# A change to a kernel

A Trainium2 kernel in Tile. Each change is traced through the code before it is run; then its result is given, and at the end why.

## The inputs

From the reference program:

~~~python
D_MODEL = 1024
BATCH = 1
SEQ = 1024
DEPTH = 2
POOL_WINDOWS = (2, 4, 8, 16)
POOL_GROUP = D_MODEL // 8
POOL_WIDTH = POOL_GROUP * len(POOL_WINDOWS)
SSM_D_INNER = D_MODEL
SSM_HEAD_DIM = 64
SSM_HEADS = SSM_D_INNER // SSM_HEAD_DIM
SSM_GROUPS = 2
SSM_STATE = 128
SSM_CONV = 4
SSM_CHUNK = 128
SSM_CONV_DIM = SSM_D_INNER + 2 * SSM_GROUPS * SSM_STATE
EVEN_IN = POOL_WIDTH + SSM_D_INNER + SSM_CONV_DIM + SSM_HEADS
EVEN_MIX = POOL_WIDTH + SSM_D_INNER
FOX_HEADS = 8
FOX_HEAD_DIM = 64
FOX_WIDTH = FOX_HEADS * FOX_HEAD_DIM
MLA_HEADS = 8
MLA_NOPE = 64
MLA_ROPE = 32
MLA_V = 64
MLA_Q_RANK = 512
MLA_KV_RANK = 256
ROPE_THETA = 10000.0
ODD_IN = 3 * FOX_WIDTH + FOX_HEADS + MLA_Q_RANK + MLA_KV_RANK + MLA_ROPE
ODD_MIX = FOX_WIDTH + MLA_HEADS * MLA_V
ATTN_BLOCK = 128
D_FF = -(-8 * D_MODEL // (3 * 256)) * 256
DEEPNORM_ALPHA = (2 * DEPTH) ** 0.25
DEEPNORM_BETA = (8 * DEPTH) ** -0.25
N_EVEN = (DEPTH + 1) // 2
N_ODD = DEPTH // 2
LN_EPS = 1e-5
RMS_EPS = 1e-6
~~~

The reference program's inputs, by name, type and shape:

~~~text
x: float32 [1, 1024, 1024]
even_w_in: float32 [1, 1024, 3088]
pool_w: float32 [1, 4, 128, 128]
pool_scale: float32 [1, 512]
conv_w: float32 [1, 4, 1536]
conv_b: float32 [1, 1536]
dt_bias: float32 [1, 16]
a_log: float32 [1, 16]
d_skip: float32 [1, 16]
ssm_norm_w: float32 [1, 1024]
even_w_out: float32 [1, 1536, 1024]
odd_w_in: float32 [1, 1024, 2344]
fgate_b: float32 [1, 8]
q_norm_w: float32 [1, 512]
w_uq: float32 [1, 512, 768]
kv_norm_w: float32 [1, 256]
w_ukv: float32 [1, 256, 1024]
odd_w_out: float32 [1, 1024, 1024]
ffn_w_gate: float32 [2, 1024, 2816]
ffn_w_up: float32 [2, 1024, 2816]
ffn_w_down: float32 [2, 2816, 1024]
ln_mix_g: float32 [2, 1024]
ln_mix_b: float32 [2, 1024]
ln_ffn_g: float32 [2, 1024]
ln_ffn_b: float32 [2, 1024]
~~~

## The kernel

This version passes the check below. Parts that the changes do not touch are left out, as marked.

~~~python
import math
from contextlib import ExitStack
from itertools import islice
import numpy as np
import concourse.bass as bass
import concourse.tile as tile
from concourse import mybir
from concourse._compat import with_exitstack
F32 = mybir.dt.float32
F32R = mybir.dt.float32r
BF16 = mybir.dt.bfloat16
AF = mybir.ActivationFunctionType
ALU = mybir.AluOpType
AX = mybir.AxisListType
PSUM = bass.MemoryType.PSUM
P = 128
T = 1024
D = 1024
KT = D // P
NT = T // P
D_FF = 2816
NFF = D_FF // P
POOL_WINDOWS = (2, 4, 8, 16)
ALPHA = 4.0 ** 0.25
LN_EPS = 1e-5
RMS_EPS = 1e-6
BIG_NEG = -3.0e38
NCH = T // P
V_CONVW, V_CONVB, V_NORMW, V_DSKIP, V_PSCALE, V_QN, V_KVN, V_DTB, V_FGB, V_LN, V_N = (
    0, 48, 60, 68, 76, 80, 84, 86, 87, 88, 136)
C_ID, C_TRI, C_TMASK, C_SEL, C_CNT, C_ALOG, C_N = 0, 128, 256, 384, 416, 480, 496
def run_all(gen):
    for _ in gen:
        pass
def weave(chain, fill, done):
    live = True
    def pull():
        nonlocal live
        if live:
            try:
                next(fill)
            except StopIteration:
                live = False
    for want in chain:
        if isinstance(want, str):
            while want not in done:
                assert live, want
                pull()
        else:
            for _ in range(want):
                pull()
    while live:
        pull()
class Trunk:
    def __init__(self, ctx, tc, ap):
        self.tc = tc
        self.nc = tc.nc
        self.ap = ap
        self.big = ctx.enter_context(tc.tile_pool(name="big", bufs=47))
        self.cst = ctx.enter_context(tc.tile_pool(name="cst", bufs=1))
        self.sm = ctx.enter_context(tc.tile_pool(name="sm", bufs=4))
        self.pp = ctx.enter_context(tc.tile_pool(name="pp", bufs=1, space=PSUM))
        self.uid = 0
        self.turns = {}
        self.pb_tags = ("p0", "p1")
        self.pf_tags = ("p3",)
        self.odd_tags = ((("p0",), ("p1", "p3")),) * 2 + ((("p0", "p1"), ("p3",)),)
        self.one = True
        self.dt_wait = 4
        self.lead_n = 3
        self.rot_wait = 2
        self.s_at = (0, 0, 0, 0)
        self.fin = 2
        self.lead_at = (3, 7)
        self.u_at = (0, 2, 4)
        self.f_wait = 3
        self.y_from = 4
        self.dve_even = ("s1", "s3", "r1", "r3")
        self.order = "111222333qqqqkk"
        self.dve = "o"
        self.g0_at = (7, 7, 7, 7)
        self.npool = (False, False)
        self.qlp = True
        self.spread = 2
        self.ahead = 1
        self.xlag = 2
        self.tail = (3, 5)
        self.dma_ahead = 2
        self.w_fox = (0, 1, 2, 3)
        self.lag_fox, self.lag_mla = 1, 1
        self.w_lat = (2, 3, 4, 4)
        self.w_mla = (0, 1, 1, 2)
        self.constants()
    def nm(self, s):
        self.uid += 1
        return f"{s}_{self.uid}"
    def slot(self, shape=(P, 1024), dt=F32, name="b"):
        return self.big.tile(list(shape), dt, tag="big", name=self.nm(name))
    def ps(self, tag, bufs):
        return self.pp.tile([P, 1024 if tag == "pa" else 512], F32, tag=tag, name=self.nm(tag), bufs=bufs)
    def pa(self):
        return self.ps("pa", 2)
    def turn(self, tags):
        self.turns[tags] = n = self.turns.get(tags, -1) + 1
        return self.ps(tags[n % len(tags)], 1)
    def pb(self):
        return self.turn(self.pb_tags)
    def pf(self):
        return self.turn(self.pf_tags)
    def pc(self, w):
        return self.ps(("p2", "p3")[w % 2], 1)
    def small(self, shape, tag, dt=F32, bufs=4):
        return self.sm.tile(list(shape), dt, tag=tag, name=self.nm(tag), bufs=bufs)
    def constants(self):
        nc, c = self.nc, self.cst
        self.con = c.tile([P, C_N], F32, name="con")
        nc.gpsimd.dma_start(out=self.con, in_=self.ap["consts"])
        self.vec = c.tile([P, V_N], F32, name="vec")
        nc.gpsimd.dma_start(out=self.vec, in_=self.ap["vecs"])
        self.ident = self.con[:, C_ID:C_ID + P]
        self.tri = self.con[:, C_TRI:C_TRI + P]
        self.cnt = self.con[:, C_CNT:C_CNT + 64]
        self.idb = c.tile([P, P], BF16, name="idb")
        self.mskb = c.tile([P, P], BF16, name="mskb")
        self.zerob = c.tile([P, P], BF16, name="zerob")
        self.ones = c.tile([P, P], F32, name="ones")
        self.sel = c.tile([P, 24], F32R, name="sel")
    def derive(self):
        nc = self.nc
        nc.vector.tensor_copy(out=self.idb, in_=self.ident)
        nc.vector.tensor_scalar(out=self.mskb, in0=self.con[:, C_TMASK:C_TMASK + P],
                                scalar1=BIG_NEG, scalar2=None, op0=ALU.mult)
        nc.vector.memset(self.zerob, 0.0)
        nc.vector.memset(self.ones, 1.0)
        nc.vector.tensor_copy(out=self.sel, in_=self.con[:, C_SEL:C_SEL + 24])
    def hi(self, out, in_, scale=None):
        if scale is None:
            self.nc.scalar.copy(out=out, in_=in_)
        else:
            self.nc.scalar.activation(out=out, in_=in_, func=AF.Copy if isinstance(scale, float) else AF.Identity,
                                      scale=scale)
    def lo(self, out, in_, hi, scale=None, eng=None):
        eng = eng or self.nc.vector
        if scale is None:
            eng.tensor_tensor(out=out, in0=in_, in1=hi.bitcast(F32), op=ALU.subtract)
        else:
            eng.scalar_tensor_tensor(out=out, in0=in_, scalar=scale, in1=hi.bitcast(F32),
                                     op0=ALU.mult, op1=ALU.subtract)
    def split(self, src, scale=None, eng=None, cols=1024, name="s"):
        h = self.slot((P, cols), F32R, name + "h")
        l = self.slot((P, cols), F32R, name + "l")
        self.hi(h, src, scale)
        self.lo(l, src, h, scale, eng)
        return h, l
    def load_raw(self, src, cols=1024, q=None, name="w"):
        raw = self.slot((P, cols), F32, name + "r")
        (q or self.nc.sync).dma_start(out=raw, in_=src)
        return raw
    def weight(self, src, cols=1024, eng=None, q=None, name="w"):
        raw = self.load_raw(src, cols, q, name)
        return self.split(raw, cols=cols, eng=eng, name=name)
    def mm3_y(self, out, pairs):
        n = len(pairs)
        mm = self.nc.tensor.matmul
        for i, (lh, ll, rh, rl) in enumerate(pairs):
            mm(out=out, lhsT=lh, rhs=rh, start=i == 0, stop=False)
            mm(out=out, lhsT=lh, rhs=rl, start=False, stop=False)
            mm(out=out, lhsT=ll, rhs=rh, start=False, stop=i == n - 1)
            if i % 4 == 3 or i == n - 1:
                yield
    def feat(self, w, xT, half, out):
        run_all(self.feat_y(w, xT, half, out))
    def feat_y(self, w, xT, half, out):
        wh, wl = (a.rearrange("p (k f) -> p k f", f=P) for a in w)
        s = slice(half * 512, half * 512 + 512)
        yield from self.mm3_y(out, [(wh[:, k], wl[:, k], xT[k][0][:, s], xT[k][1][:, s]) for k in range(len(xT))])
    def feat2_y(self, w, xT, ps):
        for h in range(2):
            yield from self.feat_y(w, xT, h, ps[:, h * 512:(h + 1) * 512])
    def tok_mm_y(self, t, lhs, ws, ps):
        ts = slice(t * P, (t + 1) * P)
        for h in range(2):
            s = slice(h * 512, h * 512 + 512)
            yield from self.mm3_y(ps[:, s], [(lhs[k][0][:, ts], lhs[k][1][:, ts], ws[k][0][:, s], ws[k][1][:, s])
                                             for k in range(len(lhs))])
    def tok_mm(self, t, lhs, ws):
        ps = self.pa()
        run_all(self.tok_mm_y(t, lhs, ws, ps))
        return ps
    def tok_halves(self, t, lhs, ws):
        ps = self.pa()
        pieces = self.tok_mm_y(t, lhs, ws, ps)
        n = -(-len(lhs) // 4)
        for h in range(2):
            for _ in range(n):
                next(pieces)
            s = slice(h * 512, h * 512 + 512)
            yield ps[:, s], s
# ... lines 199 to 211 left out
    def ln_vecs(self, g, b):
        out = []
        for v in (g, b):
            s = self.slot(name="lnv")
            self.nc.gpsimd.dma_start(out=s, in_=v.partition_broadcast(P))
            out.append(s)
        return out
    def ln_stats(self, acc, evac):
        nc = self.nc
        st = self.small((P, 2, 6), "bnst")
        for c, s in enumerate(evac):
            nc.vector.bn_stats(out=st[:, c, :], in_=acc[:, s])
        mv = self.small((P, 2), "bnmv")
        nc.vector.bn_aggr(out=mv, in_=st)
        return mv, self.rsqrt_small(mv[:, 1:2], 1, LN_EPS)
# ... lines 227 to 251 left out
    def center(self, acc, mv, r):
        nmr = self.small((P, 1), "nmr")
        self.nc.vector.scalar_tensor_tensor(out=nmr, in0=mv[:, 0:1], scalar=-1.0, in1=r, op0=ALU.mult, op1=ALU.mult)
        self.nc.scalar.activation(out=acc, in_=acc, func=AF.Identity, scale=r, bias=nmr)
    def new_xT(self):
        return [(self.slot(dt=F32R, name="xh"), self.slot(dt=F32R, name="xl")) for _ in range(KT)]
    def finish(self, accs, gb, evac, ln=None, store=None, nxt=None):
        nc = self.nc
        if ln is None:
            gb = self.ln_vecs(*gb)
            for t in range(NT):
# ... lines 263 to 266 left out
                if t < NT - self.fin:
                    nc.scalar.mul(acc, acc, r)
                    nc.gpsimd.tensor_tensor(out=acc, in0=acc, in1=gb[1], op=ALU.add)
                    nc.sync.dma_start(out=store[t * P:(t + 1) * P, :], in_=acc)
                    continue
                for h in range(2):
                    s = slice(h * 512, h * 512 + 512)
                    nc.vector.scalar_tensor_tensor(out=acc[:, s], in0=acc[:, s], scalar=r, in1=gb[1][:, s],
                                                   op0=ALU.mult, op1=ALU.add)
                    nc.sync.dma_start(out=store[t * P:(t + 1) * P, s], in_=acc[:, s])
            return
        self.xT = xT = self.new_xT()
        for t in range(NT):
# ... lines 280 to 286 left out
            if t % 4 == 3:
                for k, _ in enumerate(self.make_xT(accs, t // 4, xT, ln)):
                    if t == 7 and k in self.lead_at:
                        next(self.lead, None)
        def late():
            v = self.ln_vecs(*gb)
            for t in range(NT):
                nc.vector.tensor_tensor(out=accs[t], in0=accs[t], in1=v[0], op=ALU.mult)
                nc.vector.tensor_tensor(out=accs[t], in0=accs[t], in1=v[1], op=ALU.add)
                if store is not None:
                    nc.sync.dma_start(out=store[t * P:(t + 1) * P, :], in_=accs[t])
                yield 1
        self.late = late
    def ffn(self, l, accs, ln, store, nxt=None):
        nc, ap = self.nc, self.ap
        raw, wgu = {}, {}
        def load(j):
            if j < NFF:
                raw[j] = [self.load_raw(ap["ffn_w_gate"][l, j]), self.load_raw(ap["ffn_w_up"][l, j]),
                          self.load_raw(ap["ffn_w_down"][l, j * P:(j + 1) * P, :])]
        def split_gu(j):
            if j < NFF:
                wgu[j] = [self.split(raw[j][i], eng=nc.gpsimd, name="wgu") for i in range(2)]
# ... lines 310 to 325 left out
        def down(grp, t):
            ps = self.tok_mm(t, [g[0] for g in grp], [g[1] for g in grp])
            if first[0]:
                nc.vector.scalar_tensor_tensor(out=accs[t], in0=accs[t], scalar=ALPHA, in1=ps,
                                               op0=ALU.mult, op1=ALU.add)
            else:
                nc.vector.tensor_tensor(out=accs[t], in0=accs[t], in1=ps, op=ALU.add)
        def last(t):
            for ps, s in self.tok_halves(t, [g[0] for g in pend], [g[1] for g in pend]):
                nc.vector.tensor_tensor(out=accs[t][:, s], in0=accs[t][:, s], in1=ps, op=ALU.add)
                yield s
# ... lines 337 to 348 left out
        for j in range(NFF):
            load(j + 1)
            run_all(gu(j) if j else g)
            h = hs.pop()
            if j == 0:
                run_all(self.late())
            if pend and j < NFF - self.tail[l] + 1:
                for t in range(NT):
# ... lines 357 to 359 left out
            split_gu(j + 1)
            pend.append((self.split(h, name="h"), self.split(raw.pop(j)[2], eng=nc.gpsimd if j < NFF - 1 else None, name="wd")))
        gb = (ap["ln_ffn_g"][l], ap["ln_ffn_b"][l])
        self.finish(accs, gb, last, ln, store, nxt)
    def log1p_exp(self, x, shape, sign):
# ... lines 365 to 378 left out
        return ab
    def tok_transpose(self, xb, n):
        nc = self.nc
        ps = self.pb()
        for c in range(NCH):
            nc.tensor.transpose(out=ps[:, c * n:(c + 1) * n], in_=xb[:, c * P:(c + 1) * P],
                                identity=self.ident[0:n, 0:n])
        x = self.small((P, NCH * n), "sp_x", bufs=1)
        nc.vector.tensor_copy(out=x, in_=ps[:, 0:NCH * n])
        return x
    def cum_rows(self, da, n, st=None):
# ... lines 390 to 394 left out
        if st is None:
            st = self.slot(dt=F32R, name="stk")
        tmp = self.slot(dt=F32R, name="stt")
        for q in range(2):
            ps = self.pb()
# ... lines 400 to 408 left out
    def preload(self, units, i, ws):
        raw, spl = ws
        while len(raw) < min(i + 1 + self.ahead + self.dma_ahead, len(units)):
            u = units[len(raw)]
            raw.append(self.load_raw(u[1], u[2], q=u[4] if len(u) > 4 else None) if u[1] is not None else None)
        while len(spl) < min(i + 1 + self.ahead, len(units)):
            n = len(spl)
            spl.append(self.split(raw[n], cols=units[n][2], eng=self.nc.vector if units[n][0][0] in self.dve or units[n][0] in self.dve_even else
                                  self.nc.gpsimd, name="w") if raw[n] is not None else None)
            raw[n] = None
    def units_y(self, units, done, ws, first=0):
        for i, unit in enumerate(units):
            if i < first:
                continue
            name, body = unit[0], unit[3]
            self.preload(units, i, ws)
            w, ws[1][i] = ws[1][i], None
            yield from body(w)
            done.add(name)
    def even(self, accs, scratch, nxt):
# ... lines 429 to 431 left out
        R = 80
        st = {}
        c3 = lambda a: a.rearrange("p (c l) -> p c l", l=P)
        def dt_evac(ps):
            xb = self.slot(name="xb")[0:16]
            nc.scalar.activation(out=xb, in_=ps[32:48], func=AF.Identity, bias=vec[0:16, V_DTB:V_DTB + 1])
            nc.vector.tensor_tensor(out=xb, in0=xb, in1=ps[0:16], op=ALU.add)
            st["xb"] = xb
        def dt_chain():
            x = self.tok_transpose(st.pop("xb"), 16)
            v3 = lambda a: a.rearrange("p (c h) -> p c h", h=16)
            dt = self.cst.tile([P, P], F32, name="dt")
            sp = self.log1p_exp(x, (P, P), 1)
            nc.vector.tensor_copy(out=dt, in_=sp)
            ea = self.cst.tile([P, 16], F32, name="ea")
            nc.scalar.activation(out=ea, in_=con[:, C_ALOG:C_ALOG + 16], func=AF.Exp)
            da = self.slot((P, P), name="da")
            nc.vector.scalar_tensor_tensor(out=v3(da), in0=v3(dt), scalar=-1.0,
                                           in1=ea.unsqueeze(1).to_broadcast([P, NCH, 16]), op0=ALU.mult, op1=ALU.mult)
            yield self.dt_wait
# ... lines 452 to 454 left out
            acs = self.cst.tile([P, P], F32, name="acs")
            cdec = self.cst.tile([P, P], F32, name="cdec")
            dec = self.cst.tile([P, P], F32, name="dec")
# ... lines 458 to 460 left out
            nc.scalar.activation(out=dec, in_=dec, func=AF.Exp)
            st["dt"], st["acs"], st["cdec"], st["dec"] = (v3(a) for a in (dt, acs, cdec, dec))
            st["acr"] = self.cum_rows(v3(da), 16)
        def u_body(g):
            def body(w):
                ps = self.pa()
                yield from self.feat2_y(w, xT, ps)
                u_rest(g, ps)
            return body
# ... lines 470 to 487 left out
            def body(w):
                ps = self.pa()
                yield from self.feat2_y(w, xT, ps)
                y = self.slot(name="cv")
                cw = vec[:, V_CONVW + 4 * ci:V_CONVW + 4 * ci + 4]
                nc.scalar.activation(out=y, in_=ps, func=AF.Identity, scale=cw[:, 3:4],
                                     bias=vec[:, V_CONVB + ci:V_CONVB + ci + 1])
                for sh in (1, 2, 3):
                    nc.vector.scalar_tensor_tensor(out=y[:, sh:], in0=ps[:, :T - sh], scalar=cw[:, 3 - sh:4 - sh],
                                                   in1=y[:, sh:], op0=ALU.mult, op1=ALU.add)
                nc.scalar.activation(out=y, in_=y, func=AF.Silu)
                dst[key] = y
            return body
        def z_body(t):
            def body(w):
                ps = self.pa()
                yield from self.feat2_y(w, xT, ps)
                zt[t] = self.slot(name="z")
                nc.scalar.activation(out=zt[t], in_=ps, func=AF.Silu)
            return body
# ... lines 508 to 519 left out
        def y_split(t):
            return self.split(ys.pop(t), scale=vec[:, V_NORMW + t:V_NORMW + t + 1], name="y")
        s1 = ([], [])
        yl = []
        def s1_body(i):
            def body(w):
                s1[0].append(y_split(i))
                s1[1].append(w)
                return iter(())
            return body
        def s1_mm(t):
            def body(w):
                if t >= self.y_from and 4 + len(yl) in ys:
                    yl.append(y_split(4 + len(yl)))
                ps = self.pa()
                yield from self.tok_mm_y(t, s1[0], s1[1], ps)
                accs.append(self.slot(name="acc"))
                nc.scalar.copy(out=accs[t], in_=ps)
            return body
# ... lines 539 to 543 left out
        def s2_body(i):
            def body(w):
                s2[1].append(w)
                return iter(())
            return body
        units += [(f"r{i}", wo[(8 + i) * P:(9 + i) * P, :], 1024, s2_body(i)) for i in range(4)]
        def first():
# ... lines 551 to 553 left out
            for s in halves:
                nc.sync.dma_start(out=x0[:, s], in_=ap["xT"][0:P, s])
            rawu = self.load_raw(wt[0])
            rawx = [x0] + [self.load_raw(ap["xT"][i * P:(i + 1) * P, :], name="x") for i in range(1, KT)]
# ... lines 558 to 562 left out
            self.lo(wd[:, :, 32:48], raw, wd[:, :, 0:16])
            xT.append((self.slot(dt=F32R, name="xh"), self.slot(dt=F32R, name="xl")))
            for s in halves:
                self.hi(xT[0][0][:, s], x0[:, s])
                self.lo(xT[0][1][:, s], x0[:, s], xT[0][0][:, s])
            wu = [c3(a) for a in self.split(rawu, name="w")]
            for x in rawx[1:]:
                xT.append(self.split(x, name="x"))
# ... lines 571 to 588 left out
        def filler():
            first()
            yield from self.units_y(units, done, wpre)
        def bcast(cols, s, w):
            ps = self.pc(w)
            nc.tensor.matmul(out=ps, lhsT=cols, rhs=st["acr"][0:48, s], start=True, stop=True)
            return ps
        def prep_group(g):
            Bt, cbT = c3(self.slot(name="Bt")), c3(self.slot(name="cbT"))
            for q in range(2):
                ps = self.pb()
# ... lines 600 to 603 left out
                for c in range(4):
                    cs = slice((q * 4 + c) * P, (q * 4 + c + 1) * P)
                    nc.tensor.matmul(out=ps2[:, c * P:(c + 1) * P], lhsT=B[g][:, cs], rhs=C[g][:, cs],
                                     start=True, stop=True)
                nc.scalar.copy(out=Bt[:, q * 4:q * 4 + 4], in_=c3(ps))
                nc.vector.tensor_tensor(out=cbT[:, q * 4:q * 4 + 4], in0=c3(ps2),
                                        in1=self.tri.unsqueeze(1).to_broadcast([P, 4, P]), op=ALU.mult)
            return Bt, cbT
        def chain():
            yield units[0][0]
            yield from dt_chain()
            dtk, acs, dec, cdec = st["dt"], st["acs"], st["dec"], st["cdec"]
            v4 = lambda a: a.rearrange("p c (h n) -> p c h n", n=64)
            for g in range(2):
# ... lines 618 to 620 left out
                for t in range(4 * g, 4 * g + 4):
                    h0 = 2 * t
                    yield f"x{t}"
                    yield self.xlag
                    xdt, xe, H = (c3(self.slot(name=n)) for n in ("xdt", "xe", "H"))
                    def xstep(q):
                        ps = self.pb()
                        c4 = slice(4 * q, 4 * q + 4)
                        for c in range(4):
                            nc.tensor.transpose(out=ps[:, c * P:(c + 1) * P],
                                                in_=xs[t][:, (4 * q + c) * P:(4 * q + c + 1) * P], identity=self.ident)
                        nc.vector.tensor_tensor(out=v4(xdt[:, c4]), in0=v4(c3(ps)),
                                                in1=dtk[:, c4, h0:h0 + 2].unsqueeze(3).to_broadcast([P, 4, 2, 64]),
                                                op=ALU.mult)
                        nc.gpsimd.tensor_tensor(out=v4(xe[:, c4]), in0=v4(xdt[:, c4]),
                                                in1=dec[:, c4, h0:h0 + 2].unsqueeze(3)
                                                .to_broadcast([P, 4, 2, 64]), op=ALU.mult)
                    M = []
                    def lstep(e):
                        h = 2 * t + e
                        L = self.slot(name="L")
                        l3 = c3(L)
                        for q in range(2):
                            ps = bcast(self.sel[0:48, h:h + 1].to_broadcast([48, P]),
                                       slice(q * 512, q * 512 + 512), q)
                            nc.vector.tensor_tensor(out=l3[:, q * 4:q * 4 + 4], in0=c3(ps),
                                                    in1=acs[:, q * 4:q * 4 + 4, h:h + 1]
                                                    .to_broadcast([P, 4, P]), op=ALU.subtract)
# ... lines 649 to 676 left out
                    E = self.slot(name="E")
# ... lines 678 to 707 left out
                    yield f"z{t}"
                    nc.vector.tensor_tensor(out=y, in0=y, in1=zt.pop(t), op=ALU.mult)
                    sq = self.slot(name="sq")
                    nc.scalar.activation(out=sq, in_=y, func=AF.Square)
# ... lines 712 to 718 left out
        while len(yl) < 4:
            yl.append(y_split(4 + len(yl)))
        pool_y = []
        def pool_map(g):
            df = self.slot(name="df")
            nc.sync.dma_start(out=df, in_=scratch[g * P:(g + 1) * P, :])
            pw = self.small((P, P), "pw", bufs=2)
            nc.gpsimd.dma_start(out=pw, in_=ap["pool_w"][g])
            h, l = self.slot(dt=F32R, name="ph"), self.slot(dt=F32R, name="pl")
            for q in range(2):
                s = slice(q * 512, q * 512 + 512)
                ps = self.pb()
                nc.tensor.matmul(out=ps, lhsT=pw, rhs=df[:, s], start=True, stop=True)
                sc = vec[:, V_PSCALE + g:V_PSCALE + g + 1]
                self.hi(h[:, s], ps, sc)
                self.lo(l[:, s], ps, h[:, s], sc)
            pool_y.append((h, l))
        ps = self.pc(0)
        for t in range(NT):
            nc.tensor.matmul(out=ps[:, 2 * t:2 * t + 2], lhsT=st["ssum"][:, t * P:(t + 1) * P], rhs=self.ones[:, 0:2],
                             start=True, stop=True)
        r = self.rsqrt_small(ps[:, 0:16], 16, RMS_EPS, 1.0 / D)
        for t in range(NT):
            x = self.slot(name="x")
            nc.sync.dma_start(out=x, in_=ap["x"][t * P:(t + 1) * P, :])
            rt = r[:, 2 * t:2 * t + 1]
            nc.scalar.mul(accs[t], accs[t], rt)
            nc.vector.scalar_tensor_tensor(out=accs[t], in0=x, scalar=ALPHA, in1=accs[t], op0=ALU.mult, op1=ALU.add)
            ps = self.tok_mm(t, yl, ws)
            nc.vector.scalar_tensor_tensor(out=accs[t], in0=ps, scalar=rt, in1=accs[t], op0=ALU.mult, op1=ALU.add)
            if t == 0:
                raw = [self.load_raw(wo[k * P:(k + 1) * P, :]) for k in range(4)]
            if t == 3:
                ws2 = [self.split(x, eng=nc.gpsimd, name="wo") for x in raw]
            if 2 <= t < 6:
                pool_map(t - 2)
        ws = ws2
        gb = (ap["ln_mix_g"][0], ap["ln_mix_b"][0])
        def last(t):
            for ps, s in self.tok_halves(t, pool_y, ws):
                nc.vector.tensor_tensor(out=accs[t][:, s], in0=accs[t][:, s], in1=ps, op=ALU.add)
                yield s
        self.finish(accs, gb, last, 0, None, nxt)
    def odd(self, accs, store, spill, nxt):
        nc, ap = self.nc, self.ap
        vec = self.vec
        SC_F = 0.125
        SC_M = 96.0 ** -0.5
        st = {}
        done = set()
        xT = []
        leading = [True]
        solo = [True]
        c3 = lambda a: a.rearrange("p (c l) -> p c l", l=P)
        def halves(w, src, evac):
            both = self.pa() if solo and not leading else None
            for h in range(2):
                ps = both[:, h * 512:(h + 1) * 512] if both is not None else self.pf()
                yield from self.feat_y(w, src, h, ps)
                evac(ps, slice(h * 512, h * 512 + 512))
                if h == 0 and leading:
                    yield
        def misc_body(w):
            raw = self.load_raw(ap["odd_wm"], KT * 40, name="wm").rearrange("p (k n) -> p k n", n=40)
            wm = c3(self.slot(dt=F32R, name="wm"))
            for f, d in ((raw[:, :, 0:8].unsqueeze(2).to_broadcast([P, KT, 4, 8]), slice(0, 32)),
                         (raw[:, :, 8:40], slice(64, 96))):
                lo = slice(d.start + 32, d.stop + 32)
                o, l, h = (wm[:, :, x] for x in (d, lo, d))
                if d.start == 0:
                    o, l, h = (x.rearrange("p k (a b) -> p k a b", b=8) for x in (o, l, h))
                self.hi(o, f)
                self.lo(l, f, h)
            xb = self.slot(name="xb")[0:8]
            kr, sw, t = (self.slot(name=n) for n in ("kr", "sw", "t"))
            ps = self.pa()
            for h in range(2):
                s = slice(h * 512, h * 512 + 512)
                p = ps[:, s]
                for k in range(KT):
                    for z in range(2):
                        nc.tensor.matmul(out=p, lhsT=wm[:, k], rhs=xT[k][z][:, s], start=k == z == 0,
                                         stop=k == KT - 1 and z == 1)
                    if k % 4 == 3:
                        yield
                nc.scalar.activation(out=xb[:, s], in_=p[32:40], func=AF.Identity, bias=vec[0:8, V_FGB:V_FGB + 1])
                nc.scalar.copy(out=t[64:96, s], in_=p[96:128])
                nc.vector.tensor_tensor(out=xb[:, s], in0=xb[:, s], in1=p[0:8], op=ALU.add)
                nc.vector.tensor_tensor(out=kr[64:96, s], in0=t[64:96, s], in1=p[64:96], op=ALU.add)
            st["xb"] = xb
            for a in (0, 16):
                nc.sync.dma_start(out=sw[112 - a:128 - a], in_=kr[64 + a:80 + a])
            def rotate():
                for _ in range(self.rot_wait):
                    yield
                nc.vector.tensor_tensor(out=t[64:96], in0=kr[64:96], in1=rope[64:96], op=ALU.mult)
                nc.vector.tensor_tensor(out=kr[64:96], in0=sw[96:128], in1=rope[96:128], op=ALU.mult)
                yield
                nc.vector.tensor_tensor(out=kr[64:96], in0=kr[64:96], in1=t[64:96], op=ALU.add)
                nc.vector.tensor_copy(out=krh, in_=kr[64:96])
                self.lo(krl, kr[64:96], krh)
                yield
            defer.append(rotate())
        def f_chain():
            x = self.tok_transpose(st.pop("xb"), 8)
            lf = self.log1p_exp(x, (P, 64), -1)
            yield self.f_wait
            ps = self.pb()
            nc.tensor.matmul(out=ps[:, 0:64], lhsT=self.ones, rhs=lf, start=True, stop=True)
            pre = self.small((1, 64), "pre", bufs=1)
            nc.vector.tensor_copy(out=pre, in_=ps[0:1, 0:64])
            for c in range(1, NCH - 1):
                nc.vector.tensor_tensor(out=pre[:, c * 8:(c + 1) * 8], in0=pre[:, c * 8:(c + 1) * 8],
                                        in1=pre[:, (c - 1) * 8:c * 8], op=ALU.add)
            nc.vector.tensor_tensor(out=lf[0:1, 8:64], in0=lf[0:1, 8:64], in1=pre[:, 0:56], op=ALU.add)
            st["fr"] = self.cum_rows(lf.rearrange("p (c h) -> p c h", h=8), 8, mix)
        def v_tiles(dst, vT, rows, nh, tag):
            w = 64 * nh
            per = 512 // w
            for q in range(NT // per):
                ps = self.pb()
                for c in range(per):
                    b = q * per + c
                    nc.tensor.transpose(out=ps[:, c * w:(c + 1) * w], in_=vT[rows, b * P:(b + 1) * P],
                                        identity=self.ident[rows, rows])
                for e in range(nh):
                    src = ps.rearrange("p (c e n) -> p c e n", e=nh, n=64)[:, :, e]
                    d = c3(dst[e])[:, q * per:(q + 1) * per]
                    self.hi(d[:, :, 0:64], src)
                    self.lo(d[:, :, 64:128], src, d[:, :, 0:64])
        def fox_units(p):
            def q_body(w):
                qs = [self.slot(dt=F32R, name="qs") for _ in range(2)]
                def evac(ps, s):
                    rows = [(e, slice(64 * e, 64 * e + 64), slice(64 - 64 * e, 128 - 64 * e)) for e in range(2)]
                    for e, r, o in rows:
                        self.hi(qs[e][r, s], ps[r], SC_F)
                    for e, r, o in rows:
                        self.lo(qs[e][o, s], ps[r], qs[e][r, s], SC_F)
                yield from halves(w, xT, evac)
                st["q", p] = qs
            def k_body(w):
                kh = [self.slot(dt=F32R, name="kh") for _ in range(2)]
                kl = self.slot(dt=F32R, name="kl")
                def evac(ps, s):
                    rows = [(e, slice(64 * e, 64 * e + 64), slice(64 - 64 * e, 128 - 64 * e)) for e in range(2)]
                    for e, r, o in rows:
                        self.hi(kh[e][r, s], ps[r])
                    for e, r, o in rows:
                        self.lo(kl[r, s], ps[r], kh[e][r, s])
                    for e, r, o in rows:
                        nc.vector.tensor_copy(out=kh[e][o, s], in_=kh[e][r, s])
                yield from halves(w, xT, evac)
                st["k", p] = kh, kl
            def v_body(w):
                vT = self.slot(name="vT")
                yield from halves(w, xT, lambda ps, s: nc.scalar.copy(out=vT[:, s], in_=ps))
                vv = [self.slot(dt=F32R, name="vv") for _ in range(2)]
                v_tiles(vv, vT, slice(0, P), 2, "v")
                st["v", p] = vv
# ... lines 879 to 883 left out
        def spread(gen, every):
            for n, _ in enumerate(gen):
                if defer and n % every == 0 and next(defer[0], True):
                    defer.pop(0)
                yield
        def settle():
            while defer:
                run_all(defer.pop(0))
        def latent_units(base, n, wcol, width, out, name):
            raw = []
# ... lines 894 to 898 left out
                    def evac(ps, s):
                        nc.vector.tensor_copy(out=r[:, s], in_=ps)
                        nc.scalar.activation(out=sq[:, s], in_=ps, func=AF.Square)
# ... lines 902 to 934 left out
        def mla_units(h):
            def q_body(w):
                qr = self.slot(name="qr")
                qh, ql = self.slot(dt=F32R, name="qh"), self.slot(dt=F32R, name="ql")
                def evac(ps, s):
                    nc.scalar.mul(qr[0:64, s], ps[0:64], SC_M)
                    nc.vector.scalar_tensor_tensor(out=qr[64:128, s], in0=ps[64:128], scalar=SC_M,
                                                   in1=rope[64:128, s], op0=ALU.mult, op1=ALU.mult)
                yield from halves(w, cq, evac)
                self.hi(qh, qr)
                self.lo(ql, qr, qh, eng=nc.gpsimd if self.qlp else nc.vector)
                st["mq", h] = (qh, ql)
            def kv_body(w):
                if h < 3:
                    kbuf.append((self.slot(dt=F32R, name="kh"), self.slot(dt=F32R, name="kl")))
                    for r in (64, 96):
                        nc.gpsimd.dma_start(out=kbuf[h][0][r:r + 32], in_=krh)
# ... lines 952 to 955 left out
                vT = self.slot(name="vT")
                vv = [self.slot(dt=F32R, name="vv")]
                def evac(ps, s):
                    self.hi(kh[0:64, s], ps[0:64])
                    nc.scalar.copy(out=vT[64:128, s], in_=ps[64:128])
                    self.lo(kl[0:64, s], ps[0:64], kh[0:64, s])
# ... lines 962 to 964 left out
            def body(w):
                if h == 0:
                    settle()
                yield from q_body([a[:, 0:512] for a in w])
                yield from kv_body([a[:, 512:768] for a in w])
            return [(f"mkv{h}", ap["w_u"][h], 768, body)]
        q0, k0, v0 = fox_units(0)
        units = [q0, v0, ("misc", None, 0, misc_body), k0]
        pool = {"q": latent_units(12, 4, V_QN, 512, cq, "cq"), "k": latent_units(16, 2, V_KVN, 256, ckv, "ckv")}
        for p in range(1, 4):
            pool[str(p)] = fox_units(p)
        for c in self.order:
            units.append(pool[c].pop(0))
        wo = ap["odd_w_out"]
        g0 = ([], [])
        def g0_body(w):
            g0[len(g0[0]) > len(g0[1])].append(w)
            return iter(())
        def g0_mm(t):
            def body(w):
                a = self.slot(name="acc")
                nc.sync.dma_start(out=a, in_=store[t * P:(t + 1) * P, :])
                ts = slice(t * P, (t + 1) * P)
                for h in range(2):
                    s = slice(h * 512, h * 512 + 512)
                    ps = self.pf()
                    yield from self.mm3_y(ps, [(g0[0][k][0][:, ts], g0[0][k][1][:, ts], g0[1][k][0][:, s],
                                                g0[1][k][1][:, s]) for k in range(4)])
                    nc.vector.scalar_tensor_tensor(out=a[:, s], in0=a[:, s], scalar=ALPHA, in1=ps,
                                                   op0=ALU.mult, op1=ALU.add)
                accs.append(a)
            return body
        for h in range(8):
            units += mla_units(h)
            for i in range(4):
                if self.g0_at[i] == h:
                    units += [(f"o{i}", spill[i * P:(i + 1) * P, :], 1024, g0_body, nc.scalar),
                              (f"w{i}", wo[i * P:(i + 1) * P, :], 1024, g0_body)]
        units += [(f"G{t}", None, 0, g0_mm(t)) for t in range(NT)]
        ws = ([], [])
        for i in range(2):
            ws[0].append(self.load_raw(units[i][1]))
        yield
        for i in range(2):
            ws[1].append(self.split(ws[0][i], eng=nc.gpsimd, name="w"))
        yield
        xT.extend(self.xT)
        lead = [units[i][3](ws[1][i]) for i in range(2)]
        def leads():
            for g in lead:
                for _ in range(3):
                    next(g)
                    yield
            leading.clear()
        self.lead = leads()
        self.pf_tags = ("p2", "p3")
        for _ in range(self.lead_n):
            next(self.lead)
        yield
        run_all(self.lead)
        late = self.late
        rope = self.slot(name="rope")
        nc.scalar.dma_start(out=rope[64:128], in_=ap["rope"])
        mix = self.slot(dt=F32R, name="mix")
        krh, krl = mix[64:96], mix[96:128]
        def filler():
            self.preload(units, 1, ws)
            for g, u in zip(lead, units):
                yield from g
                done.add(u[0])
            yield from spread(self.units_y(units, done, ws, 2), self.spread)
        def qk(pairs, u):
            out = []
            for i in (2 * u, 2 * u + 1):
                nk = (i + 1) * P
                if i == 2 * u or nk > 512 or not self.one:
                    ps = self.pa()
                else:
                    ps = ps[:, 512:1024]
                if nk <= 512:
                    off, parts = 0, [(0, nk)]
                else:
                    off, parts = 512 - nk // 2, [(0, nk // 2), (nk // 2, nk)]
                S = ps[:, off:off + nk]
                qs = slice(i * P, (i + 1) * P)
                for a, b in parts:
                    for x, (l, r) in enumerate(pairs):
                        nc.tensor.matmul(out=S[:, a:b], lhsT=l[:, qs], rhs=r[:, a:b], start=x == 0,
                                         stop=x == len(pairs) - 1)
                        if x == 0 and b == nk:
                            nc.tensor.matmul(out=S[:, nk - P:nk], lhsT=self.idb, rhs=self.mskb, start=False,
                                             stop=False)
                out.append(S)
            return out
        def softmax(S, nF):
            prob = []
            n = [x.shape[1] for x in S]
            if sum(n) <= 1024:
                t = self.slot(name="prob")
                prs = [t[:, :n[0]], t[:, n[0]:n[0] + n[1]]]
            else:
                prs = [self.slot(name="prob")[:, :x] for x in n]
            l = self.small((P, 2), "l", bufs=6)
            for i, (s, pr) in enumerate(zip(S, prs)):
                nk = n[i]
                nm = self.small((P, 1), "nm", bufs=8)
                if nF is not None:
                    nc.vector.tensor_tensor_reduce(out=pr, in0=s, in1=nF[:, :nk], scale=-1.0, scalar=-BIG_NEG,
                                                   op0=ALU.add, op1=ALU.min, accum_out=nm)
                    nc.scalar.activation(out=pr, in_=pr, func=AF.Exp, bias=nm, scale=-1.0, accum_out=l[:, i:i + 1])
                else:
                    nc.vector.tensor_reduce(out=nm, in_=s, axis=AX.X, op=ALU.max, negate=True)
                    nc.scalar.activation(out=pr, in_=s, func=AF.Exp, bias=nm, accum_out=l[:, i:i + 1])
            nc.vector.reciprocal(out=l, in_=l)
            eng = nc.gpsimd if self.npool[nF is None] else nc.vector
            for i, pr in enumerate(prs):
                eng.tensor_scalar(out=pr, in0=pr, scalar1=l[:, i:i + 1], scalar2=None, op0=ALU.mult)
            return prs
        def pv(prob, vv, u, ot, e):
            nj = 2 * u + 2
            hl = {}
            def tr(jj):
                ps = self.pb()
                for y in range(2):
                    j = 2 * jj + y
                    for x in range(2):
                        o = ps[:, y * 256 + x * P:y * 256 + (x + 1) * P]
                        if j > 2 * u + x:
                            nc.tensor.matmul(out=o, lhsT=self.idb, rhs=self.zerob, start=True, stop=True)
                        else:
                            nc.tensor.transpose(out=o, in_=prob[x][:, j * P:(j + 1) * P], identity=self.ident)
                t = self.slot(dt=F32R, name="pt")
                self.hi(t[:, 0:512], ps)
                self.lo(t[:, 512:1024], ps, t[:, 0:512])
                hl[jj] = t
            po = self.pc(0)
            tr(0)
            for jj in range(nj // 2):
                if jj + 1 < nj // 2:
                    tr(jj + 1)
                for y in range(2):
                    j = 2 * jj + y
                    for z in range(2):
                        nc.tensor.matmul(out=po[:, 0:256], lhsT=vv[:, j * P:(j + 1) * P],
                                         rhs=hl[jj][:, z * 512 + y * 256:z * 512 + (y + 1) * 256],
                                         start=j == 0 and z == 0, stop=j == nj - 1 and z == 1)
            tmp = self.small((64, 256), "otmp", bufs=2)
            nc.scalar.copy(out=tmp, in_=po[64:128, 0:256])
            nc.vector.tensor_tensor(out=ot[0][64 * e:64 * e + 64, u * 256:(u + 1) * 256], in0=po[0:64, 0:256],
                                    in1=tmp, op=ALU.add)
            if e == 1 and u == NT // 2 - 1:
                nc.scalar.dma_start(out=spill[ot[1] * P:(ot[1] + 1) * P, :], in_=ot[0])
        def bias_row(h):
            nF = self.slot(name="nF")
            for q in range(2):
                s = slice(q * 512, q * 512 + 512)
                ps = self.pb()
                nc.tensor.matmul(out=ps, lhsT=self.sel[0:40, 16 + h:17 + h].to_broadcast([40, P]),
                                 rhs=st["fr"][0:40, s], start=True, stop=True)
                nc.scalar.copy(out=nF[:, s], in_=ps)
            return nF
        def heads():
            nxt = bias_row(0)
            for p in range(4):
                for n in "qkv":
                    yield f"{n}{p}"
                ot = (self.slot(name="ot"), p)
                qs, kk, vv = (st.pop((n, p)) for n in "qkv")
                for e in range(2):
                    h = 2 * p + e
                    nF = nxt
                    r = slice(64 * e, 64 * e + 64)
                    yield ([(qs[e], kk[0][e]), (qs[e][r], kk[1][r])], nF, vv[e], ot, e)
                    nxt = bias_row(h + 1) if h < 7 else None
            for h in range(8):
                yield f"mkv{h}"
                if h % 2 == 0:
                    ot = (self.slot(name="ot"), 4 + h // 2)
                (qh, ql), (kh, kl, vv) = st.pop(("mq", h)), st.pop(("mkv", h))
                yield ([(qh, kh), (ql, kh), (qh, kl)], None, vv, ot, h % 2)
        def chain():
            yield "misc"
            yield 2
            yield from f_chain()
            yield from late()
            pend = []
            n = 0
            for hd in heads():
                if isinstance(hd, str):
                    yield hd
                    continue
                solo.clear()
                self.pb_tags, self.pf_tags = self.odd_tags[0 if n < 6 else 1 if n < 8 else 2]
                pairs, nF, vv, ot, e = hd
                for u in range(NT // 2):
                    prob = softmax(qk(pairs, u), nF)
                    pend.append((prob, vv, u, ot, e))
                    if len(pend) > (self.lag_fox if n < 8 else self.lag_mla):
                        pv(*pend.pop(0))
                    yield (self.w_fox if n < 6 else self.w_lat if n < 8 else self.w_mla)[u]
                n += 1
                seen[0] = n
            for x in pend:
                pv(*x)
            self.pb_tags, self.pf_tags = ("p0", "p1"), ("p3",)
        weave(chain(), filler(), done)
        raw = []
        for i in range(4, 8):
            raw.append((self.load_raw(spill[i * P:(i + 1) * P, :], q=nc.scalar),
                        self.load_raw(wo[i * P:(i + 1) * P, :])))
        os_, ws = [], []
        for o, w in raw:
            os_.append(self.split(o, name="o"))
            ws.append(self.split(w, eng=nc.gpsimd, name="wo"))
        gb = (ap["ln_mix_g"][1], ap["ln_mix_b"][1])
        def last(t):
            for ps, s in self.tok_halves(t, os_, ws):
                nc.vector.tensor_tensor(out=accs[t][:, s], in0=accs[t][:, s], in1=ps, op=ALU.add)
                yield s
        self.finish(accs, gb, last, 2, None, nxt)
@with_exitstack
def tile_trunk(ctx, tc, ap, out):
    k = Trunk(ctx, tc, ap)
    nc = k.nc
    accs = []
    dram = ctx.enter_context(tc.tile_pool(name="dram", bufs=1, space=bass.MemoryType.DRAM))
    store = dram.tile([T, D], F32, name="store")
    scratch = dram.tile([4 * P, T], F32, name="scratch")
    spill = dram.tile([D, T], F32, name="spill")
    acc = [[], []]
    f1 = k.ffn(1, acc[1], None, out)
    odd = k.odd(acc[1], store, spill, f1)
    f0 = k.ffn(0, acc[0], 1, store, odd)
    k.even(acc[0], scratch, f0)
    run_all(f0)
    run_all(odd)
    run_all(f1)
def consts():
    c = np.zeros((P, C_N), np.float32)
    i = np.arange(P)
    c[:, C_ID:C_ID + P] = np.eye(P)
    c[:, C_TRI:C_TRI + P] = i[None, :] >= i[:, None]
    c[:, C_TMASK:C_TMASK + P] = i[None, :] > i[:, None]
    for h in range(16):
        c[h, C_SEL + h] = 1.0
        c[32 + h, C_SEL + h] = 1.0
    for h in range(8):
        c[h, C_SEL + 16 + h] = -1.0
        c[32 + h, C_SEL + 16 + h] = -1.0
    for g, w in enumerate(POOL_WINDOWS):
        c[:, C_CNT + g * 16:C_CNT + g * 16 + 16] = 1.0 / np.minimum(np.arange(16) + 1, w).astype(np.float32)
    return c
def rope_table():
    f = np.power(np.float32(10000.0), -np.arange(16, dtype=np.float32) / np.float32(16))
    a = (np.arange(T, dtype=np.float32)[None, :] * f[:, None]).astype(np.float64)
    c, s = np.cos(a), np.sin(a)
    return np.concatenate([c, c, -s, s]).astype(np.float32)
def prepare(i):
# ... lines 1223 to 1244 left out
    v[:8, V_FGB] = i["fgate_b"][0]
    wm = np.concatenate([w[:, 1536:1544], w[:, 2312:2344]], 1)
    o["odd_wm"] = wm.reshape(KT, P, 40).transpose(1, 0, 2).reshape(P, KT * 40)
    q = i["w_uq"][0].reshape(512, 8, 96)
    q = wt(np.concatenate([q, q[:, :, 80:], q[:, :, 64:80]], 2).reshape(512, 1024))
    o["w_u"] = np.concatenate([q, wt(i["w_ukv"][0])], 2)
    o["odd_w_out"] = i["odd_w_out"][0]
    o["rope"] = rope_table()
    for n, (g, l) in enumerate((("mix", 0), ("ffn", 0), ("mix", 1))):
        for k, q in enumerate("gb"):
# ... lines 1255 to 1263 left out
def kernel(**inputs):
    import concourse.bacc as bacc
    from concourse.bass_utils import run_bass_kernel_spmd
    arrays = {f"in_{n}_dram": a for n, a in prepare(inputs).items()}
    nc = bacc.Bacc("TRN2", target_bir_lowering=False, num_devices=1)
    ap = {n[3:-5]: nc.dram_tensor(n, a.shape, mybir.dt.from_np(a.dtype), kind="ExternalInput").ap()
          for n, a in arrays.items()}
    out = nc.dram_tensor("out_0_dram", (T, D), F32, kind="ExternalOutput").ap()
    with tile.TileContext(nc) as tc:
        tile_trunk(tc, ap, out)
    r = run_bass_kernel_spmd(nc, [arrays], core_ids=[0])
    return r.results[0]["out_0_dram"].reshape(1, T, D)
~~~

## The check

Each version is built for the chip and then run in the instruction-level simulator with its race detector on. The run must end, and the outputs must be finite and agree with the reference within bounds. A version can fail by a data race, a semaphore race, a deadlock, NaN or inf, wrong values, a read of memory that it has not written, or a refusal by the build. The simulator fills memory that was never written with NaN and refuses most reads of bytes that still belong to an earlier tile. Tile gives a tile its slot at its first write; tiles of one tag take their slots in the order in which the code first writes them, while other ready work may be reordered; a deadlock over slots is found when the kernel is built.

## Change 1, to the kernel above

~~~diff
--- before.py
+++ after.py
@@ -68,6 +68,7 @@
         self.one = True
         self.dt_wait = 4
         self.lead_n = 3
+        self.misc_wait = 2
         self.rot_wait = 2
         self.s_at = (0, 0, 0, 0)
         self.fin = 2
@@ -778,9 +779,9 @@
                 evac(ps, slice(h * 512, h * 512 + 512))
                 if h == 0 and leading:
                     yield
-        def misc_body(w):
+        def misc_weight():
             raw = self.load_raw(ap["odd_wm"], KT * 40, name="wm").rearrange("p (k n) -> p k n", n=40)
-            wm = c3(self.slot(dt=F32R, name="wm"))
+            st["wm"] = wm = c3(self.slot(dt=F32R, name="wm"))
             for f, d in ((raw[:, :, 0:8].unsqueeze(2).to_broadcast([P, KT, 4, 8]), slice(0, 32)),
                          (raw[:, :, 8:40], slice(64, 96))):
                 lo = slice(d.start + 32, d.stop + 32)
@@ -789,8 +790,10 @@
                     o, l, h = (x.rearrange("p k (a b) -> p k a b", b=8) for x in (o, l, h))
                 self.hi(o, f)
                 self.lo(l, f, h)
-            xb = self.slot(name="xb")[0:8]
-            kr, sw, t = (self.slot(name=n) for n in ("kr", "sw", "t"))
+        def misc_body(w):
+            wm = st.pop("wm")
+            kr, t = self.slot(name="kr"), self.slot(name="t")
+            xb = kr[0:8]
             ps = self.pa()
             for h in range(2):
                 s = slice(h * 512, h * 512 + 512)
@@ -807,12 +810,12 @@
                 nc.vector.tensor_tensor(out=kr[64:96, s], in0=t[64:96, s], in1=p[64:96], op=ALU.add)
             st["xb"] = xb
             for a in (0, 16):
-                nc.sync.dma_start(out=sw[112 - a:128 - a], in_=kr[64 + a:80 + a])
+                nc.sync.dma_start(out=t[112 - a:128 - a], in_=kr[64 + a:80 + a])
             def rotate():
                 for _ in range(self.rot_wait):
                     yield
                 nc.vector.tensor_tensor(out=t[64:96], in0=kr[64:96], in1=rope[64:96], op=ALU.mult)
-                nc.vector.tensor_tensor(out=kr[64:96], in0=sw[96:128], in1=rope[96:128], op=ALU.mult)
+                nc.vector.tensor_tensor(out=kr[64:96], in0=t[96:128], in1=rope[96:128], op=ALU.mult)
                 yield
                 nc.vector.tensor_tensor(out=kr[64:96], in0=kr[64:96], in1=t[64:96], op=ALU.add)
                 nc.vector.tensor_copy(out=krh, in_=kr[64:96])
@@ -1028,6 +1031,7 @@
         mix = self.slot(dt=F32R, name="mix")
         krh, krl = mix[64:96], mix[96:128]
         def filler():
+            misc_weight()
             self.preload(units, 1, ws)
             for g, u in zip(lead, units):
                 yield from g
@@ -1143,10 +1147,10 @@
                 (qh, ql), (kh, kl, vv) = st.pop(("mq", h)), st.pop(("mkv", h))
                 yield ([(qh, kh), (ql, kh), (qh, kl)], None, vv, ot, h % 2)
         def chain():
+            yield from late()
             yield "misc"
-            yield 2
+            yield self.misc_wait
             yield from f_chain()
-            yield from late()
             pend = []
             n = 0
             for hd in heads():
~~~

### Trace

1. The hunks in order.
 - `__init__` gains `misc_wait = 2`.
 - `misc_body` loses its weight part to `misc_weight`: one raw "big" tile of 320 columns, one "big" tile `wm`, passed on as `st["wm"]`.
 - The tiles `xb`, `kr`, `sw`, `t` become `kr` and `t`; `xb` is `kr[0:8]`.
 - The two sync DMAs write `t[112 - a:128 - a]`, and `rotate` reads `t[96:128]`.
 - `filler` calls `misc_weight()` first.
 - `chain` runs `late()` before "misc" instead of after `f_chain`.

2. Are the merged tiles overlapped wrongly? For a=0 the DMA writes `t[112:128]` from `kr[64:80]`; for a=16, `t[96:112]` from `kr[80:96]`. Together they fill rows 96 to 127, which is what `in0=t[96:128]` reads. `t[64:96]` holds the evacuated half and is rewritten in `rotate`, disjoint from 96:128. `xb` rows 0:8 are disjoint from `kr[64:96]`. The product `t[96:128]` by `rope[96:128]` has both SBUF inputs starting in one quadrant, so the Trainium skill's hang condition for two inputs in different quadrants is not met. Tile orders the DMAs against the vector writes. Nothing is lost here.

3. Is `wm` written before it is read? The loop fills columns 0:32, 32:64, 64:96 and 96:128 of every k. The first pull of `filler` runs `misc_weight`; `st.pop("wm")` comes several pulls later. Closed by `st["wm"] = wm = c3(...)`.

4. Pull counts, because `chain` now pulls differently. Leads have done three `next` calls each, so q0 and v0 have two yields left each: pulls 1 to 4. misc yields four times (pulls 5 to 8). Pull 9 marks misc done and reaches the first yield of k0. Number the yields inside `spread` n=0 at pull 5; pull 9 is n=4.
 Old: "misc" 9 pulls, 2, `f_wait` 3, late 8: heads start at n=17. New: late 8, misc 1, 2, 3: heads start at n=9. The filler is eight pulls behind when heads begin.

5. Does `rotate` still follow `cum_rows` as before? It is stepped at n=4, 6, 8 and 10; `krh` is written at n=10. `cum_rows(..., mix)` is emitted after n=9 in both versions. The body of `cum_rows` is partly left out, but the relative order is unchanged.

6. Is the "pa" tag safe at head 0? At n=9 the unit after k0 is at its second yield and holds one "pa" tile, since `solo` was still set. `w_fox` is (0, 1, 2, 3), so u=0 and u=1 run with no pull between them, then n=10 emits that unit's first evacuation, which first-writes its output tiles. At u=2 `qk` takes two "pa" tiles. The unit's remaining matmuls and its second evacuation need no new slot, so they may run ahead of the blocked write. In the old code n=17 has the same phase, modulo four. That question ends without a fault.

7. Follow the lag to the end of the fox heads. Six heads of 6 pulls bring n to 45, and `w_lat` gives 13 for each of two heads: n=71. The units: k0 n=4..7, nine fox units n=8..43, six latent units n=44..67 if each yields four times, mkv0 at n=68..71 (`cq` has four pairs, one yield per half; kv likewise, as far as printed). Parts of `latent_units`, `fox_units` and `kv_body` are left out; extra yields there would only put the filler further behind.
 So when `heads` yields "mkv0", mkv0 is not in `done`. `weave` pulls until it is, and that pull always runs on to the first yield of the next unit: `q_body` of mkv1 has put its half-0 matmuls in a tile from `self.pf()`, and its `evac` is not yet emitted.

8. Which tag does that tile have? Up to here `pf_tags` is ("p1","p3") from `odd_tags[0]` and `[1]`, one counter key. `turn` starts at 0, and each `halves` call takes two: half 0 gets p1, half 1 gets p3. mkv1 q half 0 therefore sits in p1, which has one buffer, unless an unseen line takes an odd number of turns.

9. Now the chain resumes with n=8 and sets `pb_tags` to ("p0","p1"). u=0: `qk` and `softmax` run, `pend` grows to two, so `pv` runs for head 7, u=3, with nj=8. It calls `tr` four times, alternating p0 and p1. No pull comes before: `w_mla` is (0, 1, 1, 2), so the first is after u=1.
 The `tr` on p1 needs p1 released. The release needs mkv1's `evac`: `nc.scalar.mul(qr[0:64, s], ...)`. That is the first write of `qr`, a "big" tile, and stands in the code after that `tr`'s first write of `pt`, also "big". Tiles of one tag are first written in code order, so `qr` waits for `pt`; `pt` (`self.hi(t[:, 0:512], ps)`) waits for the transposes into p1; they wait for p1; p1 waits for `qr`. The cycle does not depend on how many of the 47 slots are free.

10. Does the old code meet the same cycle? There n=53+26=79 at that point: mkv0 68..71, mkv1 72..75, mkv2 76..79. At the switch mkv2 is at its last yield, kv half 1, in p3. p3 is not in the new `pb_tags`, and its output tiles were first written before half 1. So the passing version had no holder of p1 there; the eight pulls lost from before the heads create it.

11. Remaining places. Moving `late` earlier frees eight accumulators sooner and two fewer misc tiles are taken, so "big" pressure falls. `store` is written earlier than `g0_mm` reads it. Spill loads are emitted later, not earlier. No fault there.

12. Weighing: the merged tiles and the moved weight look sound. The one fault found is the wait cycle p1, `qr`, `pt`, p1 at the first MLA head, which the builder would meet while placing slots. It rests on the parity of p1/p3 turns through partly unseen latent units. The forecast is a deadlock found at build.

Verdict before the run: it deadlocks (chance of passing: 14 in 100).

### Result

The version deadlocked.

~~~text
DeadlockException: Deadlock detected!
Tile p1_1841_11646 (needed by I-11647, InstMatmult from kernel.py::1099) is waiting for a slot of tag 'p1' of pool 'pp' (bufs=1); all of that tag's slots are held by p1_1831_11603.
Tile p3_1875_11809 (needed by I-11810, InstMatmult from kernel.py::167) is waiting for a slot of tag 'p3' of pool 'pp' (bufs=1); all of that tag's slots are held by p3_1857_11728.
Tile p0_1854_11711 (needed by I-11712, InstMatmult from kernel.py::1099) is waiting for a slot of tag 'p0' of pool 'pp' (bufs=1); all of that tag's slots are held by p0_1843_11658.
Tile pa_1859_11749 (needed by I-11750, InstMatmult from kernel.py::1056) is waiting for a slot of tag 'pa' of pool 'pp' (bufs=2); all of that tag's slots are held by pa_1848_11690, pa_1858_11741.
If the tiles on a line above must be live at the same time, raise bufs= for their tag or give some of them another tag.
  line 1276, in kernel: with tile.TileContext(nc) as tc:
~~~

## Trying a fix

Steps 8 and 9 found it: p1_1831 is mkv1's half-0 tile and p1_1841 the second `tr` of head 7's last `pv`, at line 1099; the p0, pa and p3 lines queue behind. The eight pulls counted in step 4 must return before the heads, after `f_chain`.

~~~diff
--- before.py
+++ after.py
@@ -1152,4 +1152,5 @@
             yield self.misc_wait
             yield from f_chain()
+            yield NT
             pend = []
             n = 0
~~~

Eight pulls after `f_chain` start the heads at n=17 again, so at the switch to ("p0","p1") the filler stands in mkv2's second half, in p3, with p1 free. `cum_rows` keeps its place before the `krh` write, and `late` stays early. Slots of "big" are then taken by more filler units before the heads, but no more than the passing version had. The merged rows of `kr` and `t`, never yet simulated, remain the main risk. Chance of passing: 84 in 100.

The patched version passed the check.

The run confirms that eight more pulls before the heads remove the wait cycle, and that the merged tiles and hoisted weight pass; the patched version was not run on a chip. "must return before the heads, after `f_chain`" is too strong: the tag sets in `odd_tags` could instead keep the filler out of p1 before the switch. The patch cures the fault, but gives up the heads' earlier start.

## Why change 1 failed

The rule that decides the case is the check's own: tiles of one tag are first written in code order. An evacuation that makes the first write of its output tile therefore cannot pass an earlier first write of a tile of that tag. When that earlier write waits for the PSUM slot which the evacuation would free, neither can go on. Before the change nothing but the phase of the filler protected these lines: by count, its half in flight lay outside the new tag set.

On a chip. The build stops while the instructions are being ordered, so no program exists and nothing reaches a chip.

The trace in hindsight. The forecast was right, and step 9 decided it. The message bears out step 8's parity, which rested on partly unseen `latent_units`: the holder is a p1 tile. The uids also confirm the place: p0_1854 is the first `tr` of the next `pv`, and p3_1857 the half emitted by the single pull after u=1.

Steps 4 and 7 recount to the same numbers: 9, 45, 71, then one forced pull to 72. Step 7 assumed four yields per latent unit, and the result agrees with it. Step 10's phase for the old kernel rests on the same count, and the patched version, which starts the heads at that phase again, passed.

To carry over. When a change shifts how many filler pulls precede a point where PSUM tag sets are switched, recount which half-finished unit is in flight there. Check whether it holds a single-buffer tag that the new set hands out before that unit's evacuation is emitted, when that evacuation makes the first write of its output tile and the output shares a tag with a tile that the consumer first writes earlier in the code.
